# A change to a kernel

A Trainium2 kernel in raw Bass. Each change is traced through the code before it is run; then its result is given, and at the end why.

## The inputs

From the reference program:

~~~python
D_MODEL = 1024
BATCH = 1
SEQ = 512
DEPTH = 1
GRID_W = 64
CTX_LEN = 256
HEAD_DIM = 64
NA_HEADS = 8
NA_WIDTH = NA_HEADS * HEAD_DIM
NA_WIN_H = 8
NA_WIN_W = 16
HY_WIDTH = D_MODEL // 2
HY_ORDER = 2
HY_SHORT = 3
HY_EMB = 33
HY_BANDS = (HY_EMB - 1) // 2
HY_FFN = 64
HY_FAST_DECAY = 0.3
HY_SLOW_DECAY = 1.5
HY_TARGET = 1e-2
HY_FILTER_SCALE = 0.008
HY_PROJ = (HY_ORDER + 1) * HY_WIDTH
FFN_HIDDEN = -(-(8 * D_MODEL) // (3 * 256)) * 256
N_MOD = 6
ROPE_THETA = 10000.0
RMS_EPS = 1e-6
NEG_INF = -1e30
IN_SPLITS = (NA_WIDTH, 2 * NA_WIDTH, 3 * NA_WIDTH, 3 * NA_WIDTH + HY_WIDTH,
             3 * NA_WIDTH + 2 * HY_WIDTH, 3 * NA_WIDTH + HY_PROJ, 3 * NA_WIDTH + HY_PROJ + D_MODEL)
IN_WIDTH = 3 * NA_WIDTH + HY_PROJ + 2 * D_MODEL
MEM_LEN = 256
EPS = 1e-6
MLA_HEADS = 8
Q_LORA = 384
KV_LORA = 256
D_NOPE = 64
D_ROPE = 32
D_QK = D_NOPE + D_ROPE
D_V = 64
MLA_WIDTH = MLA_HEADS * D_V
Q_BLOCK = 128
SSM_GROUPS = 32
SSM_GROUP_CH = 16
SSM_STATE = 64
DT_MIN = 1e-3
def setup_inputs(seed=0):
    out = dict(first_inputs(seed))
    for name, value in second_inputs(seed + 1).items():
        if name != "x":
            out[name + "_2"] = value
    return out
def setup_inputs(seed=0):
    import zlib
    import numpy as np
    out = dict(_drawn_inputs(seed))
    spreads = {}
    factors = {'norm1_g': 4.94,
     'norm2_g': 3.535,
     'na_rpb': 8.0,
     'norm_mix_g_2': 8.0,
     'q_a_norm_g_2': 8.0,
     'kv_a_norm_g_2': 8.0,
     'q_norm_g_2': 8.0,
     'k_norm_g_2': 8.0,
     'ssm_lambda_re_2': 64.0,
     'ssm_log_dt_2': 112.456,
     'ssm_b_re_2': 191.888,
     'ssm_b_im_2': 189.216,
     'ssm_c_re_2': 182.176,
     'ssm_c_im_2': 182.192,
     'b_glu_2': 64.0,
     'mem_norm_g_2': 8.0,
     'xq_norm_g_2': 8.0,
     'xk_norm_g_2': 8.0,
     'b_gate_2': 33.223,
     'norm_ffn_g_2': 3.737,
     'conv_b_2': 7.865,
     'ssm_lambda_im_2': 35.776}
    for name, (base, spread) in spreads.items():
        noise = np.random.default_rng([zlib.crc32(name.encode()), seed]).standard_normal(out[name].shape)
        drawn = base * np.exp(spread * noise) if base else spread * noise
        out[name] = __import__('jax').numpy.asarray(drawn.astype(out[name].dtype))
    for name, factor in factors.items():
        out[name] = (out[name] * factor).astype(out[name].dtype)
    return out
~~~

## The kernel

This version passes the check below. Parts that the changes do not touch are left out, as marked.

~~~python
import math
from contextlib import ExitStack
import numpy as np
import concourse.bass as bass
from concourse import mybir
F32 = mybir.dt.float32
F32R = mybir.dt.float32r
I32 = mybir.dt.int32
ALU = mybir.AluOpType
ACT = mybir.ActivationFunctionType
AX = mybir.AxisListType
P = 128
T = 512
TT = T // P
D = 1024
KD = D // P
CTX = 256
CT = CTX // P
HEADS = 8
HD = 64
GRID_W = 64
GRID_R = T // GRID_W
WIN_H, WIN_W = 8, 16
NEG = -1e30
HYW = 512
HT = HYW // P
EMB = 33
FW = 64
FF = 2816
FT = FF // P
QL, KVL = 384, 256
DQK, DNOPE, DROPE, DV = 96, 64, 32, 64
XH = 4
NSTATE = 64
ST = 16
LOW = 32
RING = 4
SLOT = 1024
EPS = 1e-6
TAPS = 14
VECTORS = [
# ... lines 42 to 48 left out
VECTOR_AT = {}
NV = 0
# ... lines 51 to 53 left out
ADA_SLOTS = 48
ADA_FIRST = 16
LATE_RING = 4
STAGES = [
# ... lines 58 to 61 left out
FIRST = {}
NS = 0
for _name, _n in STAGES:
    FIRST[_name] = NS
    NS += _n
BASE = 16512
TILE_BYTES = 2048
X_AT, RAW_AT, RHIGH_AT, RLOW_AT, HHIGH_AT, HLOW_AT, W = 0, 8, 16, 24, 32, 40, 48
SMALL_AT = 100
MASK_SWAP = [(i + 16) % 32 for i in range(32)]
class Chain:
    def __init__(self, engine, semaphore):
        self.engine, self.semaphore, self.count = engine, semaphore, 0
    def mark(self, instruction):
        instruction.then_inc(self.semaphore, 1)
        self.count = self.count + 1
        return self.count
    def wait(self, count):
        self.engine.wait_ge(self.semaphore, count)
    def __call__(self, instruction):
        self.wait(self.mark(instruction))
def build(nc, a, out):
    ctx = ExitStack()
    with ctx:
        def at(name, tile, tiles, dtype=F32, width=512):
            return nc.alloc_sbuf_tensor_at(name, [P, tiles, width], dtype, offset=BASE + tile * TILE_BYTES)
        def sem(name):
            return ctx.enter_context(nc.semaphore(name))
        small_bytes = [0]
        def small(name, columns, dtype=F32):
            t = nc.alloc_sbuf_tensor_at(name, [P, columns], dtype, offset=BASE + SMALL_AT * TILE_BYTES + small_bytes[0])
            small_bytes[0] += (columns * 4 + 31) // 32 * 32
            return t
        bank = ctx.enter_context(nc.psum_tensor("bank", [P, 8, 512], F32))
# ... lines 96 to 115 left out
        def v_(name, i=0, n=1, p0=0, p1=P):
            return vec[p0:p1, VECTOR_AT[name][0] + i:VECTOR_AT[name][0] + i + n]
# ... lines 118 to 183 left out
        att2 = dict(p=[att2_p[:, i] for i in range(3)], pt=at("att2_pt", W + 30, 2, width=CTX))
        qh = at("qh", W + 0, 8)
        kh = at("kh", W + 12, 4)
        kh2 = at("kh2", W + 18, 4)
        k_head = [kh[:, i] for i in range(4)] + [kh2[:, i] for i in range(4)]
        v_mla = at("v_mla", W + 8, 4)
        rope2 = at("rope2", W + 32, 2)
        rope_w = at("rope_w", W + 34, 2)
        rope_a = at("rope_a", W + 27, 1)
        pos_i = at("pos_i", W + 27, 1, I32)
# ... lines 194 to 209 left out
        gsig = at("gsig", W + 12, 2)
        gprod = at("gprod", W + 14, 2)
        raw_loaded = [sem(f"raw_loaded{i}") for i in range(RING)]
        ada_first_loaded = [sem(f"ada_first_loaded{i}") for i in range(4)]
        ada_first_used = sem("ada_first_used")
        ada_late_loaded = [sem(f"ada_late_loaded{i}") for i in range(LATE_RING)]
        ada_late_used = sem("ada_late_used")
        high_ready = sem("high_ready")
        low_ready = sem("low_ready")
        slot_used = sem("slot_used")
        dve_step = sem("dve_step")
        act_step = sem("act_step")
        pool_step = sem("pool_step")
        s5_powers, s5_table = sem("s5_powers"), sem("s5_table")
        first_loaded = sem("first_loaded")
        x_loaded = sem("x_loaded")
        ctx_loaded = sem("ctx_loaded")
        silu_loaded, silu_ready = sem("silu_loaded"), sem("silu_ready")
        mod_ready = sem("mod_ready")
        norm_squared, norm_summed, norm_mean, norm_root, norm_scaled, norm_rounded, norm_done = (
            sem("norm_" + s) for s in ("squared", "summed", "mean", "root", "scaled", "rounded", "done"))
        att_scored, att_biased, att_exp, att_turned, att_copied, att_copied2, att_summed, att_scaled = (
            sem("att_" + s) for s in ("scored", "biased", "exp", "turned", "copied", "copied2", "summed", "scaled"))
        y_rounded, y_split = sem("y_rounded"), sem("y_split")
        in_copied, kr_copied = sem("in_copied"), sem("kr_copied")
        heads_squared, heads_summed, heads_log, heads_root, heads_spread, heads_done = (
            sem("heads_" + s) for s in ("squared", "summed", "log", "root", "spread", "done"))
        out_added = sem("out_added")
        bias_loaded = [sem("bias_loaded0"), sem("bias_loaded1")]
        trig_loaded = sem("trig_loaded")
        qkv_copied, rope_done = sem("qkv_copied"), sem("rope_done")
        def norm(name, tiles, width, size, gains, shifts=None, outs=None, split=None, scratch=W + 40, ready=None):
            rows = tiles[0].shape[0]
            return dict(name=name, tiles=tiles, width=width, size=size, gains=gains, shifts=shifts, outs=outs,
                        split=split, rows=rows, ready=ready,
                        sq=at(f"{name}_sq", scratch, 2), scratch=scratch,
                        t=at(f"{name}_t", scratch + 5, 2))
        def cols(t, n, rows=P):
            return [t[0:rows, i:i + 1] for i in range(n)]
        def vcols(name, n, rows=P):
            return [v_(name, i, 1, 0, rows) for i in range(n)]
        NORMS = [
            norm("n_x1", [x[:, k] for k in range(8)], T, D, cols(gain1, 8), cols(mod, 8),
                 split=([h_high[:, k] for k in range(8)], [h_low[:, k] for k in range(8)])),
            norm("n_ctx", [ctx_in[:, k] for k in range(8)], CTX, D, cols(gain1_c, 8), cols(mod_c, 8),
                 split=([hc_high[:, k] for k in range(8)], [hc_low[:, k] for k in range(8)])),
            norm("n_x2", [x[:, k] for k in range(8)], T, D, cols(gain2, 8), [mod[:, 24 + i:25 + i] for i in range(8)],
                 ready=(out_added, 4),
                 split=([h_high[:, k] for k in range(8)], [h_low[:, k] for k in range(8)])),
# ... lines 259 to 265 left out
        NORMS += [
            norm("n_cq", [cq[:, k] for k in range(3)], T, QL, vcols("q_a", 3), scratch=W + 0, ready=(in_copied, 6),
                 split=([cq_high[:, k] for k in range(3)], [cq_low[:, k] for k in range(3)])),
            norm("n_ckv", [ckv[:, k] for k in range(2)], T, KVL, vcols("kv_a", 2), scratch=W + 0, ready=(in_copied, 9),
                 split=([ckv_high[:, k] for k in range(2)], [ckv_low[:, k] for k in range(2)])),
        ]
        NORMS += [norm("n_ffn", [x[:, k] for k in range(8)], T, D, vcols("norm_ffn", 8), ready=(out_added, 4 + 16),
                       split=([h_high[:, k] for k in range(8)], [h_low[:, k] for k in range(8)]))]
        NORM = {}
# ... lines 275 to 283 left out
            def squares(n):
                w, r = n["width"], n["rows"]
                for k, t in enumerate(n["tiles"]):
                    i = n["squares"] + k
                    if n["ready"]:
                        act.wait_ge(n["ready"][0], n["ready"][1] + k + 1)
                    if i >= 2:
                        act.wait_ge(norm_summed, i - 1)
                    nc.scalar.activation(n["sq"][0:r, i % 2, 0:w], t, ACT.Square, scale=float(n["size"]) ** -0.5) \
                      .then_inc(norm_squared, 1)
# ... lines 294 to 315 left out
        def norm_tensor(pe, n):
            w, r = n["width"], n["rows"]
            if n["index"] >= 2:
                pe.wait_ge(norm_mean, n["index"] - 1)
            for k in range(len(n["tiles"])):
                i = n["squares"] + k
                pe.wait_ge(norm_squared, i + 1)
                nc.tensor.matmul(bank[0:r, n["bank"], 0:w], ones[0:r, 0:r], n["sq"][0:r, i % 2, 0:w],
                                 start=(k == 0), stop=(k == len(n["tiles"]) - 1)).then_inc(norm_summed, 1)
# ... lines 325 to 348 left out
        BATCHES = []
        def batch(heads, ready, scratch):
            first = BATCHES[-1]["first"] + len(BATCHES[-1]["heads"]) if BATCHES else 0
            BATCHES.append(dict(index=len(BATCHES), heads=heads, ready=ready, first=first, done=first + len(heads),
                                sq=at(f"heads{len(BATCHES)}_sq", scratch, 2),
                                root=at(f"heads{len(BATCHES)}_root", scratch + 2, 1)[0:len(heads), 0]))
# ... lines 355 to 357 left out
        def heads_scalar(act, g):
            act.wait_ge(in_copied, g["ready"])
            for k, (t, _) in enumerate(g["heads"]):
                i = g["first"] + k
# ... lines 362 to 370 left out
        def heads_tensor(pe, g):
            n = len(g["heads"])
            for k, (t, _) in enumerate(g["heads"]):
                r, w = t.shape
                pe.wait_ge(heads_squared, g["first"] + k + 1)
                nc.tensor.matmul(bank[0:n, 6, 0:w], one_column[0:r, 15 - k:15 - k + n], g["sq"][0:r, (g["first"] + k) % 2, 0:w],
                                 start=(k == 0), stop=(k == n - 1)).then_inc(heads_summed, 1)
            pe.wait_ge(heads_root, g["index"] + 1)
        def spread(pe, g, k):
            r, w = g["heads"][k][0].shape
            n = len(g["heads"])
            if k >= 2:
                pe.wait_ge(heads_done, g["first"] + k - 1)
            nc.tensor.matmul(bank[0:r, 2 + k % 2, 0:w], ident[0:n, k:k + 1].to_broadcast([n, r]), g["root"][:, 0:w],
                             start=True, stop=True).then_inc(heads_spread, 1)
        def apply_roots(dve, g, k):
            t, gain = g["heads"][k]
            r, w = t.shape
            dve.wait_ge(heads_spread, g["first"] + k + 1)
            nc.vector.scalar_tensor_tensor(out=t, in0=t, scalar=v_(gain, 0, 1, 0, r), in1=bank[0:r, 2 + k % 2, 0:w],
                                           op0=ALU.mult, op1=ALU.mult).then_inc(heads_done, 1)
        ATT = []
        def half_rows(t, i, h):
            return t[64 * (h % 2):64 * (h % 2) + 64, i]
# ... lines 395 to 432 left out
        ATT_Y = {0: (0, 0), ATT1: (2, 8), ATT2: (0, 12)}
        def ahead(n):
            h, t = divmod(n - ATT2, TT)
            return h + 2 if t == 0 and h + 2 < HEADS else None
        def last_of_tile(n, lo, hi):
            if lo <= n < hi and (n == hi - 1 or ATT[n + 1]["tile"] != ATT[n]["tile"]):
                return ATT[n]["tile"]
            return None
        def att_tensor(pe, lo, hi, between=None):
            def scores(n):
# ... lines 443 to 448 left out
                if n >= ATT2 and (n - ATT2) % TT == 0:
                    pe.wait_ge(mla_roped, HEADS + (n - ATT2) // TT + 1)
                mm = nc.tensor.matmul(bank[:, n % 2, 0:s["width"]], s["q"], s["k"], start=True, stop=True)
                if s["q2"] is not None:
                    mm = nc.tensor.matmul(bank[:, 2 + n % 2, 0:CTX], s["q2"], s["k2"], start=True, stop=True)
                mm.then_inc(att_scored, 1)
            def turn(n):
                s = ATT[n]
                keys, near = len(s["values"]), s["near"]
                pe.wait_ge(att_scaled, n + 1)
                if n >= 1:
                    pe.wait_ge(att_copied, n)
                if s["seconds"] >= 1:
                    pe.wait_ge(att_copied2, s["seconds"])
                for i in range(keys):
                    b, c = (4, i) if i < near else (5, i - near)
                    mm = nc.tensor.transpose(bank[:, b, c * P:(c + 1) * P], s["p"][:, i * P:(i + 1) * P], ident[:, :])
                mm.then_inc(att_turned, 1)
# ... lines 467 to 505 left out
            def copied(n):
                s = ATT[n]
                keys, near = len(s["values"]), s["near"]
                if keys > near:
                    act.wait_ge(att_turned, n + 1)
                    if n >= 2:
                        act.wait_ge(att_summed, n - 1)
                    nc.scalar.activation(s["at"]["pt"][:, n % 2, near * P:keys * P], bank[:, 5, 0:(keys - near) * P],
                                         ACT.Copy).then_inc(att_copied2, 1)
            def rounded(n):
                c = last_of_tile(n, lo, hi)
                if c is not None:
                    act.wait_ge(att_summed, n + 1)
                    if lo == ATT2 and c == 3:
                        act.wait_ge(s5_powers, 1)
                    nc.scalar.activation(y_high[:, 4 * branch + c], bank[:, 6 + c % 2], ACT.Copy).then_inc(y_rounded, 1)
# ... lines 522 to 533 left out
        def att_vector(dve, link, lo, hi, between=None):
            branch, before = ATT_Y[lo]
            def biased(n):
                s = ATT[n]
                j = n % 2
                dve.wait_ge(att_scored, n + 1)
                if n >= s["buffers"]:
                    dve.wait_ge(att_turned, n - s["buffers"] + 1)
                if n < ATT1 and s["first"]:
                    dve.wait_ge(bias_loaded[s["head"] % 2], 16 * (s["head"] // 2 + 1))
                w = s["width"]
                start = NEG
                if s["q2"] is not None:
                    link(nc.vector.reduce_max(att_max[:, j:j + 1], bank[:, 2 + j, 0:CTX], AX.X))
                    start = att_max[:, j:j + 1]
                link(nc.vector.tensor_tensor_reduce(s["p"][:, 0:w], bank[:, j, 0:w], s["table"], s["scale"], start,
                                                    ALU.add, ALU.max, att_max[:, 2 + j:3 + j]))
                nc.vector.tensor_scalar(att_neg[:, j:j + 1], att_max[:, 2 + j:3 + j], -1.0, None,
                                        ALU.mult).then_inc(att_biased, 1)
            def summed(n):
                s = ATT[n]
                j = n % 2
                dve.wait_ge(att_exp, n + 1)
                total = att_sums[:, 2 * j:2 * j + 1]
                if s["q2"] is not None:
                    link(nc.vector.tensor_tensor(att_total[:, j:j + 1], total, att_sums[:, 2 * j + 1:2 * j + 2], ALU.add))
                    total = att_total[:, j:j + 1]
                link(nc.vector.reciprocal(att_total[:, j:j + 1], total))
            def scaled(n):
                s = ATT[n]
                p = s["p"][:, 0:len(s["values"]) * P]
                nc.vector.tensor_scalar(p, p, att_total[:, n % 2:n % 2 + 1], None, ALU.mult).then_inc(att_scaled, 1)
            def copied(n):
                s = ATT[n]
                dve.wait_ge(att_turned, n + 1)
                if n >= 2:
                    dve.wait_ge(att_summed, n - 1)
                near = s["near"]
                nc.vector.tensor_copy(s["at"]["pt"][:, n % 2, 0:near * P], bank[:, 4, 0:near * P]).then_inc(att_copied, 1)
            def split(n):
                c = last_of_tile(n, lo, hi)
                if c is not None:
                    dve.wait_ge(y_rounded, before + c + 1)
                    nc.vector.tensor_tensor(y_low[:, 4 * branch + c], bank[:, 6 + c % 2], y_high[:, 4 * branch + c],
                                            ALU.subtract).then_inc(y_split, 1)
            biased(lo)
            for n in range(lo, hi):
                if n + 1 < hi:
                    biased(n + 1)
                summed(n)
                if n > lo:
                    copied(n - 1)
                scaled(n)
                if between:
                    between(n)
                split(n - 3)
            copied(hi - 1)
            for n in range(hi - 3, hi):
                split(n)
            dve.wait_ge(y_split, before + 4)
        def product(o, w_high, w_low, a_high, a_low, start, stop):
            nc.tensor.matmul(o, w_high, a_high, start=start, stop=False)
            nc.tensor.matmul(o, w_high, a_low, start=False, stop=False)
            return nc.tensor.matmul(o, w_low, a_high, start=False, stop=stop)
        def block_of(position, k, n=P):
            return ring_high[:, position, k * P:k * P + n], ring_low[:, position, k * P:k * P + n]
        def tile_product(o, position, first, acts, each=None):
            for k, (ah, al) in enumerate(acts):
                if each:
                    each(k)
                wh, wl = block_of(position, first + k)
                mm = product(o, wh, wl, ah, al, k == 0, k == len(acts) - 1)
            return mm
        def split_high(act, n, it=0):
            if isinstance(it, int) and n >= NS:
                return
            act.wait_ge(raw_loaded[n % RING], 16 * (n // RING + 1) + it * 16)
            if n >= RING:
                act.wait_ge(slot_used, it * 4 + (n - RING + 1))
            nc.scalar.activation(ring_high[:, n % RING], raw[:, n % RING], ACT.Copy).then_inc(high_ready, 1)
        H = [(h_high[:, k], h_low[:, k]) for k in range(8)]
        HC = [(hc_high[:, k], hc_low[:, k]) for k in range(8)]
        HM = [(hm_high[:, k], hm_low[:, k]) for k in range(8)]
        M_ = [(m_high[:, k], m_low[:, k]) for k in range(8)]
        CQ = [(cq_high[:, k], cq_low[:, k]) for k in range(3)]
        CKV = [(ckv_high[:, k], ckv_low[:, k]) for k in range(2)]
        GY = [(gy_high[:, k], gy_low[:, k]) for k in range(4)]
# ... lines 621 to 629 left out
        up_gate, up_prod, up_rounded, up_low, up_centre, up_conv = (
            sem("up_" + s) for s in ("gate", "prod", "rounded", "low", "centre", "conv"))
        mem_loaded, mask_loaded, mla_roped, pos_loaded, rope_arg, rope_sin = (
            sem(s) for s in ("mem_loaded", "mask_loaded", "mla_roped", "pos_loaded", "rope_arg", "rope_sin"))
        s5_arg, s5_sin, s5_in, s5_rotated, s5_states, s5_out, s5_y, s5_gelu = (
            sem("s5_" + s) for s in ("arg", "sin", "in", "rotated", "states", "out", "y", "gelu"))
# ... lines 636 to 640 left out
        def s5v(i, n=16):
            return s5[:, 16 * i:16 * i + n]
        DT, TH, WH, RE, PO, AN, SI, CO, MAG, ARE, AIM, DEN, FRE, FIM, PR, PI_, NPR, NPI = range(18)
        block = ctx.enter_context(nc.Block())
        @block.sync
        def _(sp):
            def load(position, index):
                sp.dma_start(raw[:, position], a["stream"][bass.ds(index, 1)].rearrange("a p n -> (a p) n")) \
                  .then_inc(raw_loaded[position], 16)
            for j in range(2):
                load(j, ADA_SLOTS + j)
            for j in range(ADA_FIRST):
                sp.dma_start(ada_first[j], a["stream"][j]).then_inc(ada_first_loaded[j // 4], 16)
            for j in range(2, RING):
                load(j, ADA_SLOTS + j)
            with sp.Fori(1, NS // RING) as i:
                for j in range(RING):
                    sp.wait_ge(low_ready, i * RING + (j - RING + 1))
                    load(j, i * RING + (ADA_SLOTS + j))
            for n in range(NS // RING * RING, NS):
                sp.wait_ge(low_ready, n - RING + 1)
                load(n % RING, ADA_SLOTS + n)
        @block.gpsimd
        def _(pool):
            def split_low(position, n):
                pool.wait_ge(high_ready, n)
                nc.gpsimd.tensor_tensor(ring_low[:, position], raw[:, position], ring_high[:, position],
                                        ALU.subtract).then_inc(low_ready, 1)
            def split_rounds(lo, hi):
                with pool.Fori(lo, hi) as i:
                    for j in range(RING):
                        split_low(j, i * RING + (j + 1))
            s5_slot = FIRST["glu"] + 2
            assert s5_slot % RING == 0
            split_rounds(0, s5_slot // RING)
            link = Chain(pool, pool_step)
            tt = nc.gpsimd.tensor_tensor
            def double(k):
                pr, pi, npr, npi = s5v(PR), s5v(PI_), s5v(NPR), s5v(NPI)
                low_bits = LOW.bit_length() - 1
                if k < low_bits:
                    re, im = (powers[:, r].rearrange("p (a n) -> p a n", a=ST) for r in range(2))
                    m = 2 ** k
                else:
                    re, im = (powers_high[:, 0, r * 256:r * 256 + 256].rearrange("p (a n) -> p a n", a=ST) for r in range(2))
                    m = 2 ** (k - low_bits)
                if k == 0:
                    link(nc.gpsimd.tensor_copy(pr, s5v(CO)))
                    link(nc.gpsimd.tensor_copy(pi, s5v(SI)))
                if m == 1:
                    link(nc.gpsimd.memset(re[:, :, 0:1], 1.0))
                    link(nc.gpsimd.memset(im[:, :, 0:1], 0.0))
                new_re, new_im = re[:, :, m:2 * m], im[:, :, m:2 * m]
                tmp = powers_tmp[:, 0, 0:ST * m].rearrange("p (a n) -> p a n", a=ST)
                br, bi = (v.rearrange("p (a n) -> p a n", n=1).to_broadcast([P, ST, m]) for v in (pr, pi))
                link(tt(new_re, re[:, :, 0:m], br, ALU.mult))
                link(tt(tmp, im[:, :, 0:m], bi, ALU.mult))
                link(tt(new_re, new_re, tmp, ALU.subtract))
                link(tt(new_im, re[:, :, 0:m], bi, ALU.mult))
                link(tt(tmp, im[:, :, 0:m], br, ALU.mult))
                if 2 ** (k + 1) == T:
                    tt(new_im, new_im, tmp, ALU.add).then_inc(s5_powers, 1)
                    pool.wait_ge(s5_powers, 1)
                    return
                link(tt(new_im, new_im, tmp, ALU.add))
                link(tt(npr, pr, pr, ALU.mult))
                link(tt(npi, pi, pi, ALU.mult))
                link(tt(npr, npr, npi, ALU.subtract))
                link(tt(npi, pr, pi, ALU.mult))
                link(nc.gpsimd.tensor_scalar(pi, npi, 2.0, None, ALU.mult))
                link(nc.gpsimd.tensor_copy(pr, npr))
            pool.wait_ge(s5_sin, 2)
            pool.wait_ge(mla_roped, 1)
            pool.wait_ge(kr_copied, HEADS)
            for k in range(T.bit_length() - 1):
                double(k)
            pool.wait_ge(att_scored, ATT2 + 24)
            for s in range(ST):
                if s >= 2:
                    pool.wait_ge(s5_states, s - 1)
                shape = [P, T // LOW, LOW]
                low_re, low_im = (powers[:, r, s * LOW:(s + 1) * LOW].rearrange("p (a n) -> p a n", a=1).to_broadcast(shape)
                                  for r in range(2))
                high_re, high_im = (powers_high[:, 0, r * 256 + s * 16:r * 256 + s * 16 + 16]
                                    .rearrange("p (a n) -> p a n", n=1).to_broadcast(shape) for r in range(2))
                e_re, e_im, t0, t1 = (v.rearrange("p (a n) -> p a n", n=LOW) for v in (
                    tab[:, 2 * (s % 2)], tab[:, 2 * (s % 2) + 1], tab_tmp[:, 0], tab_tmp[:, 1]))
                link.mark(tt(e_re, low_re, high_re, ALU.mult))
                first = link.mark(tt(t0, low_im, high_im, ALU.mult))
                link.mark(tt(e_im, low_re, high_im, ALU.mult))
                second = link.mark(tt(t1, low_im, high_re, ALU.mult))
                link.wait(first)
                link.mark(tt(e_re, e_re, t0, ALU.subtract))
                link.wait(second)
                tt(e_im, e_im, t1, ALU.add).then_inc(s5_table, 1)
                pool.wait_ge(s5_table, s + 1)
            split_rounds(s5_slot // RING, NS // RING)
            for n in range(NS // RING * RING, NS):
                split_low(n % RING, n + 1)
        @block.scalar
        def _(act):
# ... lines 742 to 755 left out
            def first_slots():
                for n in range(2):
                    split_high(act, n)
# ... lines 759 to 792 left out
            def load_late(i):
                if i < ADA_SLOTS - ADA_FIRST:
                    if i >= LATE_RING:
                        act.wait_ge(ada_late_used, i - LATE_RING + 1)
                    act.dma_start(ada_late[i % LATE_RING], a["stream"][ADA_FIRST + i]) \
                       .then_inc(ada_late_loaded[i % LATE_RING], 16)
            def next_loads(n):
                load_late(n + LATE_RING - 1)
                h = n // TT + 1
                if n % TT == 1 and 2 <= h < HEADS:
                    act.wait_ge(att_biased, TT * (h - 1))
                    act.dma_start(bias1[:, h % 2], a["bias"][h]).then_inc(bias_loaded[h % 2], 16)
# ... lines 805 to 854 left out
            def splits(stage):
                with act.Fori(0, 2) as i:
                    for j in range(4):
                        split_high(act, FIRST[stage] + j + 2, i)
            def down_splits(stage):
                for half in range(2):
                    n = FIRST[stage] + 11 * half
                    split_high(act, n + 2)
                    with act.Fori(0, 2) as i:
                        for j in range(4):
                            split_high(act, n + 1 + j + 2, i)
                    split_high(act, n + 11)
                    split_high(act, n + 12)
# ... lines 868 to 890 left out
            def mem_v_slots():
                for j in range(4):
                    split_high(act, FIRST["mem_v"] + j)
            norm_scalar(act, "n_mix", before_rounding=mem_v_slots)
            for j in range(4):
                n = FIRST["mem_k"] + j
                act.wait_ge(slot_used, n + 1)
                copy(kx[:, j], bank[:, j, 0:CTX], ACT.Copy).then_inc(in_copied, 1)
            for j in range(2):
                split_high(act, FIRST["in2"] + j)
            act.wait_ge(slot_used, FIRST["mem_v"] + 4)
            for t in range(CT):
                copy(vx[:, t], bank[:, 4 + t], ACT.Copy).then_inc(in_copied, 1)
            dests = [cq[:, i] for i in range(3)] + [ckv[:, i] for i in range(2)] + [kr[64:96, 0]] \
                + [xq[:, i] for i in range(4)] + [u_ssm[:, i] for i in range(4)]
            act.wait_ge(norm_done, NORM["n_mem"]["done"])
            for j, dst in enumerate(dests):
# ... lines 908 to 911 left out
                src = bank[64:96, j % 4] if j == 5 else bank[:, j % 4]
                copy(dst, src, ACT.Copy).then_inc(in_copied, 1)
                if j == 6:
                    split_high(act, n + 3)
# ... lines 916 to 919 left out
                if j in (10, 11):
                    act.wait_ge(rope_arg, j - 9)
                    copy(rope2[64:96, 11 - j], rope_a[64:96, 0], ACT.Sin).then_inc(rope_sin, 1)
            for j in range(4):
                n = FIRST["q_b"] + j
                split_high(act, n + 2)
                act.wait_ge(slot_used, n + 1)
                for i in range(2):
                    copy(qh[0:DQK, 2 * j + i], bank[0:DQK, (2 * j + i) % 4], ACT.Copy).then_inc(in_copied, 1)
            heads_scalar(act, BATCHES[0])
            att_scalar(act, ATT1, ATT2)
# ... lines 931 to 933 left out
            for h in range(HEADS):
                copy(k_head[h][0:DNOPE], bank[64 * (h % 2):64 * (h % 2) + 64, 4 + h // 2], ACT.Copy).then_inc(in_copied, 1)
            split_high(act, n + 3)
            act.wait_ge(slot_used, n + 2)
            act.wait_ge(kr_copied, HEADS)
            heads_scalar(act, BATCHES[1])
            for t in range(TT):
                copy(v_mla[:, t], bank[:, t], ACT.Copy).then_inc(in_copied, 1)
            def load_s5(n):
                if n == ATT2 + 20:
                    act.wait_ge(att_scored, ATT2 + 16)
                    act.dma_start(bmat[0][:, :, :], a["ssm_b"][0]).then_inc(s5_b[0], 16)
                if n == ATT3 - 1:
                    act.wait_ge(att_scored, ATT3)
                    act.dma_start(cmat[:, :, :], a["ssm_c"]).then_inc(s5_c, 16)
# ... lines 949 to 992 left out
        def _(pe):
# ... lines 994 to 996 left out
            def ready(n):
                pe.wait_ge(low_ready, n + 1)
            def normalised(name):
                n = NORM[name]
                return lambda k: pe.wait_ge(norm_done, n["done"] - len(n["tiles"]) + k + 1)
# ... lines 1002 to 1015 left out
            def token_major(stage, groups):
                for i in range(4):
                    n = FIRST[stage] + i
                    ready(n)
                    for kk in range(2):
                        k = 2 * i + kk
                        wh, wl = (r[:, n % RING, kk * 512:kk * 512 + 512] for r in (ring_high, ring_low))
                        for b, (ah, al), t in groups:
                            s = slice(t * P, (t + 1) * P)
                            last = product(bank[:, b], ah[:, k, s], al[:, k, s], wh, wl, k == 0, k == 7)
                    last.then_inc(slot_used, 1)
# ... lines 1027 to 1054 left out
            with pe.Fori(0, 3) as part:
                for j in range(4):
                    n = FIRST["hyena_in"] + j
                    pe.wait_ge(low_ready, part * 4 + (n + 1))
                    pe.wait_ge(conv_done, part * 4 + (j + 1))
                    tile_product(bank[:, j], n % RING, 0, H).then_inc(slot_used, 1)
# ... lines 1061 to 1084 left out
            def merge_tensor(stage, branches, tiles):
                with pe.Fori(0, branches) as b:
                    for p in range(4):
                        q = 4 * (p % 2)
                        for i in range(2):
                            n = FIRST[stage] + 3 * p + i
                            pe.wait_ge(low_ready, b * 12 + (n + 1))
                            pe.wait_ge(merge_added, b * 8 + (tiles + 2 * p + i + 1))
                            tile_product(bank[:, q + i], n % RING, 0, H).then_inc(slot_used, 1)
                        n = FIRST[stage] + 3 * p + 2
                        pe.wait_ge(low_ready, b * 12 + (n + 1))
                        ys = [(y_high[:, bass.ds(b * 4 + k, 1)].rearrange("p a n -> p (a n)"),
                               y_low[:, bass.ds(b * 4 + k, 1)].rearrange("p a n -> p (a n)")) for k in range(4)]
# ... lines 1098 to 1100 left out
            def out_tensor(stage, tiles, merges):
                def merged_tile(k):
                    pe.wait_ge(merge_low, merges - 8 + max(k + 1, 6))
                for j in range(8):
                    n = FIRST[stage] + j
                    pe.wait_ge(low_ready, n + 1)
                    pe.wait_ge(out_added, tiles + j + 1)
                    tile_product(bank[:, j % 4], n % RING, 0, M_, None if j else merged_tile).then_inc(slot_used, 1)
            def up_tensor(stage, name, freed, before, each):
                def four_slots(i, first):
                    for q in range(2):
                        for g in range(2):
                            n = FIRST[stage] + 2 * q + g
                            pe.wait_ge(low_ready, i * 4 + (n + 1))
                            if g == 0:
                                pe.wait_ge(freed, i * (2 * each) + (before + each * (q + 1)))
                            tile_product(bank[:, 2 * q + g], n % RING, 0, H, first if q == g == 0 else None) \
                                .then_inc(slot_used, 1)
# ... lines 1119 to 1121 left out
            def down_tensor(stage, before):
                pe.wait_ge(up_low, before + 18)
                for half in range(2):
                    def one(n, hidden, wait, start, stop):
                        pe.wait_ge(low_ready, wait)
                        for kk in range(2):
                            ah, al = hidden(kk)
                            for m in range(4):
                                wh, wl = block_of(n % RING, 4 * kk + m)
                                last = product(bank[:, 4 - 4 * half + m], wh, wl, ah, al, start and kk == 0, stop and kk == 1)
                        last.then_inc(slot_used, 1)
# ... lines 1133 to 1136 left out
                            def tiles(kk, j=j):
                                k = bass.ds(i * 8 + (2 * (1 + j) + kk), 1)
                                return tuple(t[:, k].rearrange("p a n -> p (a n)") for t in (hid_high, hid_low))
# ... lines 1140 to 1159 left out
            for j in range(14):
                n = FIRST["in2"] + j
                ready(n)
                pe.wait_ge(in_copied, j + 1 if j < 4 else IN_MEM + j - 3)
                tile_product(bank[:, j % 4], n % RING, 0, H, None if j else normalised("n_mix")).then_inc(slot_used, 1)
                if j == 7:
# ... lines 1166 to 1168 left out
            for j in range(4):
                n = FIRST["q_b"] + j
                ready(n)
                for i in range(2):
                    h = 2 * j + i
                    pe.wait_ge(in_copied, IN_IN2 + max(h - 3, 0))
                    for k, (ah, al) in enumerate(CQ):
                        wh, wl = block_of(n % RING, 3 * i + k, DQK)
                        last = product(bank[0:DQK, h % 4], wh, wl, ah, al, k == 0, k == 2)
                last.then_inc(slot_used, 1)
            pe.wait_ge(in_copied, IN_QB)
            heads_tensor(pe, BATCHES[0])
            for k in range(4):
# ... lines 1182 to 1197 left out
            for k in range(2):
                if k == 0:
                    pe.wait_ge(in_copied, IN_K + 4)
                spread(pe, BATCHES[1], k)
            att_tensor(pe, ATT2, ATT3, lambda n: ahead(n) and spread(pe, BATCHES[1], ahead(n)))
            pe.wait_ge(y_split, 16)
            def s5_output(s):
                pe.wait_ge(s5_states, s + 1)
                i = s // 4
                if s % 4 == 0 and i >= 2:
                    pe.wait_ge(s5_y, i - 1)
                q = s % 4 * 32
                mats = [m[:, s * 32:(s + 1) * 32] for m in (cmat[:, 0], cmat_minus[:, 0], cmat[:, 1], cmat[:, 1])]
                for r in range(4):
                    last = mm(bank[q:q + 32, 4 + i % 2], mats[r], s5s[:, r], start=(r == 0), stop=(r == 3))
                last.then_inc(s5_out, 1)
# ... lines 1214 to 1240 left out
        def _(dve):
            link = Chain(dve, dve_step)
            tt, ts, stt = nc.vector.tensor_tensor, nc.vector.tensor_scalar, nc.vector.scalar_tensor_tensor
            MAGIC = 12582912.0
            TAU = (6.28125, 0.0019350051879882812, 3.019915981956753e-07)
            def reduce_angle(value, whole, last):
                link(ts(whole, value, 1.0 / (2 * math.pi), MAGIC, ALU.mult, ALU.add))
                link(ts(whole, whole, -MAGIC, None, ALU.add))
                for part in TAU:
                    link(stt(out=value, in0=whole, scalar=-part, in1=value, op0=ALU.mult, op1=ALU.add))
                return ts(last, value, 3.1415925, -3.1415925, ALU.min, ALU.max)
# ... lines 1252 to 1257 left out
            def modulation(weights, rows, m, target, used):
                nc.vector.tensor_tensor_reduce(ada_prod[:, 0], weights, rows[:, 0], 1.0, v_("b_ada", m), ALU.mult, ALU.add,
                                               target[:, m:m + 1]).then_inc(used, 1)
# ... lines 1261 to 1284 left out
            def late_modulation(n):
                dve.wait_ge(ada_late_loaded[n % LATE_RING], 16 * (n // LATE_RING + 1))
                if n:
                    dve.wait_ge(ada_late_used, n)
                modulation(ada_late[n % LATE_RING], silu_rows, ADA_FIRST + n, mod, ada_late_used)
# ... lines 1290 to 1371 left out
            def add_to_x(k, b, gate):
                xk = x[:, k] if isinstance(k, int) else x[:, bass.ds(k, 1)].rearrange("p a n -> p (a n)")
                if gate is None:
                    return tt(xk, xk, bank[:, b], ALU.add)
                g = mod[:, gate + k:gate + k + 1] if isinstance(k, int) else mod[:, bass.ds(k + gate, 1)]
                return stt(out=xk, in0=bank[:, b], scalar=g, in1=xk, op0=ALU.mult, op1=ALU.add)
            def out_vector(stage, gate):
                with dve.Fori(0, 2) as i:
                    for j in range(4):
                        dve.wait_ge(slot_used, i * 4 + (FIRST[stage] + j + 1))
                        add_to_x(i * 4 + j, j, gate).then_inc(out_added, 1)
            def down_vector(stage, gate):
                for half in range(2):
                    dve.wait_ge(slot_used, FIRST[stage] + 11 * (half + 1))
                    for m in range(4):
                        add_to_x(4 * half + m, 4 - 4 * half + m, gate).then_inc(out_added, 1)
# ... lines 1388 to 1407 left out
            LOG2E, LN2_HIGH, LN2_LOW = 1.4426950408889634, 0.693359375, -2.12194440e-4
            def exact_exp(dst, src, whole, rest, poly):
                bias = MAGIC + 127.0
                link(ts(rest, src, 88.0, -87.0, ALU.min, ALU.max))
                link(ts(whole, rest, LOG2E, bias, ALU.mult, ALU.add))
                link(ts(poly, whole, -bias, None, ALU.add))
                link(stt(out=rest, in0=poly, scalar=-LN2_HIGH, in1=rest, op0=ALU.mult, op1=ALU.add))
                link(stt(out=rest, in0=poly, scalar=-LN2_LOW, in1=rest, op0=ALU.mult, op1=ALU.add))
                link(ts(whole.bitcast(I32), whole.bitcast(I32), 23, None, ALU.logical_shift_left))
                link(ts(poly, rest, 1.0 / math.factorial(7), None, ALU.mult))
                for d in range(6, 0, -1):
                    link(stt(out=poly, in0=poly, scalar=1.0 / math.factorial(d), in1=rest, op0=ALU.add, op1=ALU.mult))
                link(stt(out=dst, in0=poly, scalar=1.0, in1=whole, op0=ALU.add, op1=ALU.mult))
            exact_exp(s5v(DT), v_("log_dt", 0, 16), s5v(WH), s5v(RE), s5v(PO))
            link(tt(s5v(TH), v_("lam_im", 0, 16), s5v(DT), ALU.mult))
# ... lines 1423 to 1435 left out
            link(tt(s5v(DEN), s5v(DEN), s5v(WH), ALU.add))
            link(nc.vector.reciprocal(s5v(DEN), s5v(DEN)))
            link(tt(s5v(FRE), s5v(ARE), lr, ALU.mult))
            link(tt(s5v(WH), s5v(AIM), li, ALU.mult))
# ... lines 1440 to 1445 left out
            dve.wait_ge(pos_loaded, 16)
            value, whole = rope_w[64:96, 0], rope_w[64:96, 1]
            angle = rope_a[64:96, 0]
            link(nc.vector.tensor_copy(value, pos_i[64:96, 0]))
            link(ts(value, value, v_("inv_freq", 0, 1, 64, 96), None, ALU.mult))
            reduce_angle(value, whole, angle).then_inc(rope_arg, 1)
            dve.wait_ge(rope_sin, 1)
            link(ts(rope2[64:96, 1], rope2[64:96, 1], v_("rope_sign", 0, 1, 64, 96), None, ALU.mult))
            link(ts(value, angle, math.pi / 2, None, ALU.add))
            reduce_angle(value, whole, angle).then_inc(rope_arg, 1)
            dve.wait_ge(rope_sin, 2)
            def rotate(count, head):
                link(nc.vector.stream_shuffle(value, head, mask=MASK_SWAP))
                link(tt(value, value, rope2[64:96, 1], ALU.mult))
                link(tt(whole, head, rope2[64:96, 0], ALU.mult))
                tt(head, value, whole, ALU.add).then_inc(mla_roped, 1)
                dve.wait_ge(mla_roped, count + 1)
            def rotate_query(n):
                step = n - ATT1
                if 1 <= step < 13:
                    apply_roots(dve, BATCHES[0], step + 3)
                if 6 <= step < 6 + HEADS:
                    h = step - 6
                    dve.wait_ge(heads_done, 2 * XH + h + 1)
                    rotate(h, qh[64:96, h])
            for k in range(4):
                apply_roots(dve, BATCHES[0], k)
            dve.wait_ge(mask_loaded, 16)
            att_vector(dve, link, ATT1, ATT2, rotate_query)
            for h in range(HEADS):
                nc.vector.tensor_copy(k_head[h][64:96], kr[64:96, 0]).then_inc(kr_copied, 1)
            for h in range(2):
                apply_roots(dve, BATCHES[1], h)
                dve.wait_ge(heads_done, BATCHES[1]["first"] + h + 1)
                rotate(HEADS + h, k_head[h][64:96])
            def rotate_ahead(n):
                h, t = divmod(n - ATT2, TT)
                if t == 1 and ahead(n - 1):
                    apply_roots(dve, BATCHES[1], h + 2)
                if h + 2 < HEADS and t == 2:
                    dve.wait_ge(heads_done, BATCHES[1]["first"] + h + 3)
                    rotate(HEADS + h + 2, k_head[h + 2][64:96])
            att_vector(dve, link, ATT2, ATT3, rotate_ahead)
            for s in range(ST):
                e_re, e_im = tab[:, 2 * (s % 2)], tab[:, 2 * (s % 2) + 1]
                in_re, in_im = bank[:, 2 * (s % 2)], bank[:, 2 * (s % 2) + 1]
                r0, r1, t0, t1 = s5r[:, 0], s5r[:, 1], s5t[:, 0], s5t[:, 1]
                dve.wait_ge(s5_in, s + 1)
                dve.wait_ge(s5_table, s + 1)
                link.mark(tt(r0, in_re, e_re, ALU.mult))
                real = link.mark(tt(t0, in_im, e_im, ALU.mult))
                link.mark(tt(r1, in_im, e_re, ALU.mult))
                imag = link.mark(tt(t1, in_re, e_im, ALU.mult))
                link.wait(real)
                real = link.mark(tt(r0, r0, t0, ALU.add))
                link.wait(imag)
                tt(r1, r1, t1, ALU.subtract).then_inc(s5_rotated, 1)
                decay_b = s5[:, 16 * MAG + s:16 * MAG + s + 1].to_broadcast([P, T])
                link.wait(real)
                link.mark(nc.vector.tensor_tensor_scan(t0, decay_b, r0, 0.0, ALU.mult, ALU.add))
                dve.wait_ge(s5_rotated, s + 1)
                scanned = link.mark(nc.vector.tensor_tensor_scan(t1, decay_b, r1, 0.0, ALU.mult, ALU.add))
                if s == 0:
                    dve.wait_ge(s5_c, 16)
                    c_re, c_im, minus, p0, p1 = (v.rearrange("p (a n) -> p a n", n=32) for v in (
                        cmat[:, 0], cmat[:, 1], cmat_minus[:, 0], gy[:, 0], gy[:, 1]))
# ... lines 1512 to 1522 left out
                link.wait(scanned)
                link.mark(tt(s5s[:, 0], t0, e_re, ALU.mult))
                link.mark(tt(s5s[:, 1], t1, e_im, ALU.mult))
                link.mark(tt(s5s[:, 2], t0, e_im, ALU.mult))
                tt(s5s[:, 3], t1, e_re, ALU.mult).then_inc(s5_states, 1)
                dve.wait_ge(s5_states, s + 1)
# ... lines 1529 to 1565 left out
INS = ["x", "c", "c_ctx", "ctx", "mem", "stream", "vectors", "ones", "identity", "one_column", "trig1", "bias", "hy_w3", "hy_z", "hy_w12", "decay",
       "dft1", "dft2", "cmask", "positions", "ssm_b", "ssm_c"]
def constants():
    out = {"ones": np.ones((P, P), np.float32), "identity": np.eye(P, dtype=np.float32)}
    out["one_column"] = np.tile((np.arange(31) == 15).astype(np.float32), (P, 1))
# ... lines 1571 to 1592 left out
        both = np.stack([np.cos(ang), np.sin(ang)]).astype(f32)
        out[name] = both.reshape(2, TT, P, T).transpose(2, 0, 1, 3).reshape(P, 8, T).copy()
    mask = np.zeros((P, T), f32)
# ... lines 1596 to 1598 left out
def k_tiles(w, columns=P):
    k, n = w.shape
    return w.reshape(k // P, P, n).transpose(1, 0, 2)
def slots_by_tile(w):
    k, n = w.shape
    return w.reshape(k // P, P, n // P, P).transpose(2, 1, 0, 3).reshape(n // P, P, -1)
def slots_of(w, k_each, n_all):
    k, n = w.shape
    return w.reshape(k // P // k_each, k_each, P, n).transpose(0, 2, 1, 3).reshape(-1, P, k_each * n)
def slots_down(w):
    return np.concatenate([slots_of(np.ascontiguousarray(w[:, h * 512:h * 512 + 512]), 2, 512) for h in range(2)])
def slots_pairs(w1, w2):
    s1, s2 = slots_by_tile(w1), slots_by_tile(w2)
    return np.stack([s1, s2], 1).reshape(-1, P, SLOT)
def slots_merge(gates, outs):
    parts = []
    for g, o in zip(gates, outs):
        gs = slots_by_tile(g)
        os_ = slots_by_tile(o).reshape(4, 2, P, 512).transpose(0, 2, 1, 3).reshape(4, P, SLOT)
        for p in range(4):
            parts += [gs[2 * p:2 * p + 1], gs[2 * p + 1:2 * p + 2], os_[p:p + 1]]
    return np.concatenate(parts)
def padded(blocks, n=SLOT):
    out = np.zeros((1, P, n), blocks.dtype)
    out[0, :, :blocks.shape[1]] = blocks
    return out
def feature_columns(v):
    v = np.asarray(v).reshape(-1)
    if v.size % P:
        out = np.zeros((P, 1), np.float32)
        out[:v.size, 0] = v
        return out
    return v.reshape(-1, P).T
def lay_out(i):
    i = {k: np.asarray(v) for k, v in i.items()}
    d = constants()
    def tokens(v):
        return v[0].T.reshape(KD, P, -1).transpose(1, 0, 2).copy()
# ... lines 1637 to 1699 left out
    freq[64:96] = np.tile(inv, 2)
# ... lines 1701 to 1712 left out
    assert [c.shape[1] for c in columns] == [n for _, n in VECTORS]
    d["vectors"] = np.concatenate(columns, 1).astype(np.float32, copy=False)
    return {k: np.ascontiguousarray(d[k]) for k in INS}
def kernel(**inputs):
    import concourse.bacc as bacc
    from concourse.bass_utils import run_bass_kernel_spmd
    arrays = lay_out(inputs)
    nc = bacc.Bacc("TRN2", target_bir_lowering=False, num_devices=1)
    aps = {k: nc.dram_tensor(f"in_{k}", v.shape, mybir.dt.from_np(v.dtype), kind="ExternalInput").ap()
           for k, v in arrays.items()}
    out = nc.dram_tensor("out_0", (KD, P, T), F32, kind="ExternalOutput").ap()
    build(nc, aps, out)
    r = run_bass_kernel_spmd(nc, [{f"in_{k}": v for k, v in arrays.items()}], core_ids=[0])
    y = r.results[0]["out_0"]
    return np.ascontiguousarray(y.reshape(D, T).T)[None]
~~~

## The check

Each version is built for the chip and then run in the instruction-level simulator with its race detector on. The run must end, and the outputs must be finite and agree with the reference within bounds. A version can fail by a data race, a semaphore race, a deadlock, NaN or inf, wrong values, a read of memory that it has not written, or a refusal by the build. The simulator fills memory that was never written with NaN and refuses most reads of bytes that still belong to an earlier tile.

## Change 1, to the kernel above

~~~diff
--- before.py
+++ after.py
@@ -231,7 +231,7 @@
         att_scored, att_biased, att_exp, att_turned, att_copied, att_copied2, att_summed, att_scaled = (
             sem("att_" + s) for s in ("scored", "biased", "exp", "turned", "copied", "copied2", "summed", "scaled"))
         y_rounded, y_split = sem("y_rounded"), sem("y_split")
-        in_copied, kr_copied = sem("in_copied"), sem("kr_copied")
+        in_copied, kr_copied, partner_shuffled = sem("in_copied"), sem("kr_copied"), sem("partner_shuffled")
         heads_squared, heads_summed, heads_log, heads_root, heads_spread, heads_done = (
             sem("heads_" + s) for s in ("squared", "summed", "log", "root", "spread", "done"))
         out_added = sem("out_added")
@@ -671,10 +671,24 @@
                     for j in range(RING):
                         split_low(j, i * RING + (j + 1))
             s5_slot = FIRST["glu"] + 2
-            assert s5_slot % RING == 0
-            split_rounds(0, s5_slot // RING)
+            assert s5_slot % RING == 0 and FIRST["kv_b"] == s5_slot - RING
+            split_rounds(0, s5_slot // RING - 1)
             link = Chain(pool, pool_step)
             tt = nc.gpsimd.tensor_tensor
+            value, whole = rope_w[64:96, 0], rope_w[64:96, 1]
+            def turn(head, shuffled, roped):
+                pool.wait_ge(partner_shuffled, shuffled)
+                link(tt(value, value, rope2[64:96, 1], ALU.mult))
+                link(tt(whole, head, rope2[64:96, 0], ALU.mult))
+                tt(head, value, whole, ALU.add).then_inc(mla_roped, 1)
+                pool.wait_ge(mla_roped, roped)
+            for n in (s5_slot - 4, s5_slot - 3):
+                split_low(n % RING, n + 1)
+            pool.wait_ge(low_ready, s5_slot - 2)
+            for h in range(HEADS):
+                turn(qh[64:96, h], h + 1, h + 1)
+            for n in (s5_slot - 2, s5_slot - 1):
+                split_low(n % RING, n + 1)
             def double(k):
                 pr, pi, npr, npi = s5v(PR), s5v(PI_), s5v(NPR), s5v(NPI)
                 low_bits = LOW.bit_length() - 1
@@ -710,10 +724,11 @@
                 link(nc.gpsimd.tensor_scalar(pi, npi, 2.0, None, ALU.mult))
                 link(nc.gpsimd.tensor_copy(pr, npr))
             pool.wait_ge(s5_sin, 2)
-            pool.wait_ge(mla_roped, 1)
             pool.wait_ge(kr_copied, HEADS)
             for k in range(T.bit_length() - 1):
                 double(k)
+                if k >= 1 and k + 1 < HEADS:
+                    turn(k_head[k + 1][64:96], HEADS + k, HEADS + k + 2)
             pool.wait_ge(att_scored, ATT2 + 24)
             for s in range(ST):
                 if s >= 2:
@@ -1467,13 +1482,16 @@
                 if 6 <= step < 6 + HEADS:
                     h = step - 6
                     dve.wait_ge(heads_done, 2 * XH + h + 1)
-                    rotate(h, qh[64:96, h])
+                    if h:
+                        dve.wait_ge(mla_roped, h)
+                    nc.vector.stream_shuffle(value, qh[64:96, h], mask=MASK_SWAP).then_inc(partner_shuffled, 1)
             for k in range(4):
                 apply_roots(dve, BATCHES[0], k)
             dve.wait_ge(mask_loaded, 16)
             att_vector(dve, link, ATT1, ATT2, rotate_query)
             for h in range(HEADS):
                 nc.vector.tensor_copy(k_head[h][64:96], kr[64:96, 0]).then_inc(kr_copied, 1)
+            dve.wait_ge(mla_roped, HEADS)
             for h in range(2):
                 apply_roots(dve, BATCHES[1], h)
                 dve.wait_ge(heads_done, BATCHES[1]["first"] + h + 1)
@@ -1484,7 +1502,8 @@
                     apply_roots(dve, BATCHES[1], h + 2)
                 if h + 2 < HEADS and t == 2:
                     dve.wait_ge(heads_done, BATCHES[1]["first"] + h + 3)
-                    rotate(HEADS + h + 2, k_head[h + 2][64:96])
+                    dve.wait_ge(mla_roped, HEADS + h + 2)
+                    nc.vector.stream_shuffle(value, k_head[h + 2][64:96], mask=MASK_SWAP).then_inc(partner_shuffled, 1)
             att_vector(dve, link, ATT2, ATT3, rotate_ahead)
             for s in range(ST):
                 e_re, e_im = tab[:, 2 * (s % 2)], tab[:, 2 * (s % 2) + 1]
~~~

### Trace

1. The diff, hunk by hunk.
 - A semaphore `partner_shuffled` is added.
 - Pool's first `split_rounds` stops one round early. Two low splits, a wait on `low_ready`, eight `turn` calls on `qh[64:96, h]` and two more low splits follow. `turn` uses `value`/`whole` (`rope_w`), `rope2`, `mla_roped` and `pool_step`.
 - `pool.wait_ge(mla_roped, 1)` goes. Key turns for heads 2..7 are placed among the `double(k)` calls.
 - DVE `rotate_query` keeps only the shuffle, with a wait on `mla_roped`.
 - `dve.wait_ge(mla_roped, HEADS)` is added before the key loop.
 - `rotate_ahead` keeps only the shuffle, with a wait.

2. Names and bytes. `mla_roped` and `rope_w` are made before the Block, and `link` and `tt` precede `turn`. Pool's `value` is `rope_w[64:96, 0]`, the same bytes that DVE's `value` names. Every operand of `turn` is in SBUF at partitions 64..95, and the Trainium skill ("GPSIMD Engine Reference") forbids Pool only PSUM. `tensor_tensor` with `mult` and `add` is already used on Pool, so the operation is legal. No memory is added.

3. Slot arithmetic. The new assert wants `FIRST["kv_b"] == s5_slot - 4`, i.e. kv_b + 4 = glu + 2, so kv_b has two slots with glu next. STAGES is left out. The weights are 256 x 1024, which is 2 k-tiles x 1024 = 2048 columns, or two slots of 1024. The scalar code's `split_high(act, n + 3)` after the key copies fits two glu slots behind kv_b. The count agrees as far as it is printed.

4. Do the low splits stay complete and in order? Rounds 0..s5_slot/4-2 cover slots up to s5_slot-5. The singles do s5_slot-4 and -3, each waiting `high_ready >= n+1`, and later -2 and -1. After -3, `low_ready` totals s5_slot-2, exactly the value waited for. The later rounds start at s5_slot/4. None is skipped or doubled.

5. Can Pool block before the query turns? The splits of kv_b and kv_b+1 need `high_ready` up to s5_slot-2. ACT issues them in the q_b loop, `split_high(act, n + 2)` at j=2,3, before `att_scalar(act, ATT1, ATT2)`. Those need `slot_used` up to q_b+2, which PE gives in q_b, and raw loads that need `low_ready` q_b+1 and q_b+2, from the rounds. Nothing there depends on a query turn.

6. Query turns by hand.
 - h=0: DVE at step 6 waits `heads_done >= 9`, shuffles, and `partner_shuffled`=1. Pool waits 1, multiplies `value` (linked), writes `whole` (linked), adds into the head, and `mla_roped`=1.
 - h=1: DVE waits `mla_roped >= 1` before overwriting `value`.
 - h=7: DVE waits 7 and signals 8; Pool reaches `mla_roped`=8.
 The read of `value` is therefore finished before each new shuffle, and the head's shuffle read before Pool writes the head.

7. Are `rope2` and `whole` visible to Pool? `rope2[64:96, 1]` ends in a linked DVE multiply. `rope2[64:96, 0]` comes from ACT's Sin, and DVE waits `rope_sin >= 2` before any shuffle. The final reads of the old `whole` precede `rope_arg` 2. Pool inherits all of it through `partner_shuffled >= 1`.

8. The handover to DVE. `dve.wait_ge(mla_roped, 8)` stands before `apply_roots` and `rotate(8, ...)`. DVE then increments to 9 and 10 with waits for each. Pool cannot increment meanwhile, since its next turn wants `partner_shuffled >= 9`, which DVE gives only after `mla_roped >= 10`. Could different increments meet one value? No: the two engines' increments form one ordered sequence.

9. `kr_copied` now rises before all query turns are known finished. Who uses it? ACT squares the keys and copies `v_mla` at W+8..11, while `qh` is W+0..7 and `rope_w` W+34..35. BATCHES[1]'s scratch address is left out. It could not safely have overlain `rope_w` or `rope2`, which the key rotations still needed, but an overlap with `qh` would also have destroyed queries needed in ATT2. Pool waits `kr_copied` after its own turns.

10. Key turns by hand. After `double(1)`: `turn(k_head[2], 9, 11)`. DVE at ATT2+2 (h=0, t=2) waits `mla_roped >= 10` and signals 9, so Pool makes 11. At k=3, `turn(k_head[4], 11, 13)`: DVE at ATT2+10 waits 12 and signals 11. At k=6, `turn(k_head[7], 14, 16)`: DVE at ATT2+22 waits 15 and signals 14. The loop's k=7 and k=8 add none. Six turns cover heads 2..7.

11. PE reads. Before head h, PE waits `mla_roped >= 9 + h`. For h=0 that is 9, which implies all eight queries through the wait for 8. For h=2 it is 11, Pool's add into `k_head[2]`. The rows 0..63 were scaled before DVE's `heads_done` wait and shuffle, so they are ordered through Pool as well.

12. Is there a cycle? Head 2 is first scored for ATT2+8, and its shuffle is at ATT2+2. Pool's doubling needs the glu high splits, which ACT issues around the kv copies (partly left out, `n + 3` printed) before ATT2, and `s5_sin` 2, asked before too. `s5_powers` comes after `double(8)`, hence after DVE reaches ATT2+22. ACT waits for it only at `c == 3`, the final tile at ATT3-1. Pool's `att_scored` wait follows the loop. The waits point forward only.

13. The removed wait `mla_roped, 1` on Pool is replaced by `pool.wait_ge(partner_shuffled, shuffled)` in the eight query turns, which brings Pool DVE's work before each shuffle; its own `pool.wait_ge(mla_roped, roped)` up to 8 shows only that Pool's turns are finished. The doubles now run later into ATT2. `powers_tmp`'s location is left out, but the printed `s5_powers` wait guards the y tile whatever the timing, and `tab` is written after the loop.

14. Pool cores and same-engine hazards. The skill warns that consecutive Pool instructions are no barrier between cores. Each turn multiply is linked and the add is waited for, so `double` and `split_low` start after it. On DVE, both shuffles follow a `heads_done` wait for that head, so the just-scaled rows are not read stale. The end of ATT2 on DVE implies `mla_roped` 16 through the scores, so reuse of `rope_w` in the S5 part is ordered too.

15. Weighing: no fault was found. The riskiest new access is DVE's shuffle into `value` while Pool may still be multiplying from it. It is closed by `dve.wait_ge(mla_roped, h)` and `dve.wait_ge(mla_roped, HEADS + h + 2)`. What remains open is hidden placement and STAGES. The forecast is a pass.

Verdict before the run: it passes the check (chance of passing: 87 in 100).

### Result

The version passed the check.

## Why change 1 passed

A near version failed with a data race:

~~~text
RaceCondition: Serialization hazard (Pool instruction with Q7 core 4 reading SBUF partitions 64-79 then Pool instruction with Q7 core 0 reading SBUF partitions 64-79): the earlier instruction is Pool instruction #191 and engine Pool is only synchronized with Pool instructions through #189 when the current instruction issues; two Q7 cores both reading, or both writing, the same 16 SBUF partitions at the same time can corrupt data and hang the Pool engine (seen on trn2 hardware). Make the Pool engine wait for the earlier instruction's completion before it issues the current one.
Earlier instruction:
[cut]
~~~

From that version to this one:

~~~diff
--- before.py
+++ after.py
@@ -679,5 +679,5 @@
             def turn(head, shuffled, roped):
                 pool.wait_ge(partner_shuffled, shuffled)
-                link.mark(tt(value, value, rope2[64:96, 1], ALU.mult))
+                link(tt(value, value, rope2[64:96, 1], ALU.mult))
                 link(tt(whole, head, rope2[64:96, 0], ALU.mult))
                 tt(head, value, whole, ALU.add).then_inc(mla_roped, 1)
@@ -685,4 +685,5 @@
             for n in (s5_slot - 4, s5_slot - 3):
                 split_low(n % RING, n + 1)
+            pool.wait_ge(low_ready, s5_slot - 2)
             for h in range(HEADS):
                 turn(qh[64:96, h], h + 1, h + 1)
~~~

The rule is in the message: two Q7 cores must not read, or both write, the same 16 partitions at once. Cores are counted from the operand's start partition. `split_low` covers all partitions from 0, so core 4 serves 64-79. `turn` works on `rope_w[64:96, 0]`, so core 0 serves 64-79.

The new code puts two `split_low` calls directly before the first `turn`. `pool.wait_ge(low_ready, s5_slot - 2)` holds that turn until the split of slot `s5_slot - 3` has completed, since that split raises `low_ready` to exactly `s5_slot - 2`. `partner_shuffled` comes from DVE, and no printed wait behind it covers these two splits.

The near version lacks this wait. Its message has core 4 reading 64-79 in #191, then core 0 reading 64-79, with Pool synchronized only through #189. #191 is likely the second split and the later instruction the first multiply of `turn`. The other differing line, `link.mark` against `link`, separates two instructions that both start at partition 64, so it does not fit the message.

The other borders are closed: `pool.wait_ge(mla_roped, roped)` after each turn, and the linked `tensor_copy(pr, npr)` at the end of each doubling that a key turn follows.

On a chip. No chip run of this version is shown, and a pass in the simulator leaves that open.

The trace in hindsight. The forecast was right, but the deciding border was not tested. Step 4 counted `low_ready` as "exactly the value waited for" without saying what the wait protects. Step 14 covered only turn to `double` or `split_low`, never split to turn, nor the shift of cores between start 0 and start 64. Step 15 named DVE's shuffle as the riskiest access; its waits hold, yet the near run broke elsewhere. The printed numbers recount correctly: `mla_roped` 8, 10, 11, 13, 16, and steps ATT2+2, +10, +22. Steps 3, 9, 12 and 13 rested partly on left-out lines (STAGES, scratch placement, glu splits, `powers_tmp`); the pass settles them for the checker only.

To carry over. When Pool work on operands starting at partition 64 is placed next to Pool work starting at partition 0, check both borders for a wait on the earlier instruction's completion, even if the two share no bytes.
